# A change to a kernel

A Trainium2 kernel in raw Bass. Each change is traced through the code before it is run; then its result is given, and at the end why.

## The inputs

From the reference program:

~~~python
D_MODEL = 1024
BATCH = 1
SEQ = 512
DEPTH = 2
GRID_W = 64
CTX_LEN = 256
N_MIXERS = 2
N_CONV_LAYERS = (DEPTH + 1) // 2
N_NA_LAYERS = DEPTH // 2
CONV_WIDTH = 31
NA_HEADS = 16
NA_HEAD_DIM = D_MODEL // NA_HEADS
NA_KH = 8
NA_KW = 16
NA_KB_W = 2 * NA_KW
NA_NCB = GRID_W // NA_KW
D_FF = ((8 * D_MODEL // 3 + 127) // 128) * 128
FFN_CONV_WIDTH = 3
N_MOD = 6
RMS_EPS = 1e-6
LN_EPS = 1e-5
NEG_INF = -1e30
kernel_name = 'hybrid_conv_natten_dit_block'
_drawn_inputs = setup_inputs
def setup_inputs(seed: int = 0) -> dict:
    key = jax.random.key(seed)
    ks = iter(jax.random.split(key, 32))
    D, F = D_MODEL, D_FF
    def nrm(shape, s):
        return jax.random.normal(next(ks), shape, jnp.float32) * s
    def gain(shape):
        return 1.0 + nrm(shape, 0.05)
    return {
        'x': nrm((BATCH, SEQ, D), 1.0),
        'c': nrm((BATCH, D), 1.0),
        'ctx': nrm((BATCH, CTX_LEN, D), 1.0),
        'c_ctx': nrm((D,), 1.0),
        'mod_w': nrm((DEPTH, D, N_MOD * D), 0.5 * D ** -0.5),
        'mod_b': nrm((DEPTH, N_MOD * D), 0.02),
        'mix_pre_g': gain((DEPTH, D)),
        'mix_post_g': gain((DEPTH, D)),
        'ffn_pre_g': gain((DEPTH, D)),
        'ffn_post_g': gain((DEPTH, D)),
        'cv_w_pw1': nrm((N_CONV_LAYERS, D, 2 * D), D ** -0.5),
        'cv_b_pw1': nrm((N_CONV_LAYERS, 2 * D), 0.02),
        'cv_w_dw': nrm((N_CONV_LAYERS, CONV_WIDTH, D), CONV_WIDTH ** -0.5),
        'cv_b_dw': nrm((N_CONV_LAYERS, D), 0.02),
        'cv_ln_g': gain((N_CONV_LAYERS, D)),
        'cv_ln_b': nrm((N_CONV_LAYERS, D), 0.02),
        'cv_w_pw2': nrm((N_CONV_LAYERS, D, D), D ** -0.5),
        'cv_b_pw2': nrm((N_CONV_LAYERS, D), 0.02),
        'na_w_qkv': nrm((N_NA_LAYERS, D, 3 * D), D ** -0.5),
        'na_w_o': nrm((N_NA_LAYERS, D, D), D ** -0.5),
        'na_rpb': nrm((N_NA_LAYERS, NA_HEADS, 2 * NA_KH - 1, 2 * NA_KW - 1), 0.5),
        'ffn_w_up': nrm((DEPTH, D, 2 * F), D ** -0.5),
        'ffn_w_dw': nrm((DEPTH, FFN_CONV_WIDTH, F), FFN_CONV_WIDTH ** -0.5),
        'ffn_b_dw': nrm((DEPTH, F), 0.02),
        'ffn_w_down': nrm((DEPTH, F, D), F ** -0.5),
    }
def setup_inputs(seed=0):
    import zlib
    import numpy as np
    out = dict(_drawn_inputs(seed))
    spreads = {}
    factors = {'mix_pre_g': 2.71,
     'mix_post_g': 2.726,
     'ffn_post_g': 2.815,
     'cv_b_pw1': 8.0,
     'cv_b_dw': 3.941,
     'cv_ln_g': 2.868,
     'cv_ln_b': 7.479,
     'cv_b_pw2': 4.441,
     'ffn_b_dw': 7.896}
    for name, (base, spread) in spreads.items():
        noise = np.random.default_rng([zlib.crc32(name.encode()), seed]).standard_normal(out[name].shape)
        drawn = base * np.exp(spread * noise) if base else spread * noise
        out[name] = jnp.asarray(drawn.astype(out[name].dtype))
    for name, factor in factors.items():
        out[name] = (out[name] * factor).astype(out[name].dtype)
    return out
~~~

## The kernel

This version passes the check below. Parts that the changes do not touch are left out, as marked.

~~~python
from contextlib import ExitStack
import concourse.bass as bass
from concourse import mybir
F32 = mybir.dt.float32
F32R = mybir.dt.float32r
ALU = mybir.AluOpType
# ... lines 7 to 12 stand in the diff
LN_EPS = 1e-5
GRID_W, NA_KH, NA_KW = 64, 8, 16
KB_W = 2 * NA_KW
LAT, CTX = "lat", "ctx"
def col_starts():
    return [min(max(n * NA_KW - NA_KW // 2, 0), GRID_W - KB_W) for n in range(GRID_W // NA_KW)]
class Phase:
    def __init__(self, name, kind, side, iters, kts, src, ring=RING, lo="pool", acc_evacs=0, width=P):
        self.name, self.kind, self.side, self.iters, self.kts, self.src = name, kind, side, iters, kts, src
        self.ring, self.lo, self.acc_evacs = ring, lo, acc_evacs
        self.per, self.width = len(kts), width
        self.split = kind != "ada"
    def slot(self, j):
        return j % self.ring
def lay_out_counts(phases, evacs_before):
    blk = spl = 0
# ... lines 29 to 32 left out
    for ph in phases:
        ph.blk0, ph.spl0, ph.evac0 = blk, spl, evac
        ph.landed0, ph.user0, ph.reader0 = list(landed), list(user), list(reader)
# ... lines 36 to 46 left out
def build(nc, x, ctx, mod_w, cv_w_pw1, cv_w_pw2, na_w_qkv, na_w_o, ffn_w_up, ffn_w_down, na_rpb,
          vectors, ident_in, mask_in, out):
    L, D = x.shape
    C = ctx.shape[0]
    N = {LAT: L, CTX: C}
    KD = D // P
    F = ffn_w_down.shape[1]
    KF = F // P
    MOD = 6 * KD
    TAPS = vectors["cv_w_dw"].shape[0] // KD
    PADC = TAPS // 2
    HEAD_D = 64
    NB = GRID_W // NA_KW
    SCALE = HEAD_D ** -0.5
    RPB_ROWS, RPB_COLS = na_rpb.shape[2], na_rpb.shape[3]
    RPB_HEAD = RPB_ROWS * RPB_COLS
    HEADS = na_rpb.shape[1]
# ... lines 64 to 72 left out
    def w_cols(w, r0, kt, c, width=P):
        return w[r0:r0 + kt * P, ds(c, width)].rearrange("(k p) n -> p k n", p=P)
# ... lines 75 to 77 left out
    phases = {}
    def phase(name, kind, side, iters, kts, src, **kw):
        phases[name] = Phase(name, kind, side, iters, kts, src, **kw)
# ... lines 81 to 84 left out
    def add_pw1(name, side):
        phase(name, "glu", side, KD // 2, [KD] * 4,
              lambda it, j: w_cols(cv_w_pw1[0], 0, KD, it * (2 * P) + (j % 2) * D + (j // 2) * P),
              acc_evacs=2 * KD)
    def add_square(name, side, w):
        phase(name, "y", side, KD // 4, [KD] * 4,
              lambda it, j: w_cols(w, 0, KD, it * (4 * P) + j * P), acc_evacs=KD)
    def add_up(name, side, layer):
        phase(name, "up", side, KF // 2, [KD] * 4,
              lambda it, j: w_cols(ffn_w_up[layer], 0, KD, it * (2 * P) + (j % 2) * F + (j // 2) * P),
              acc_evacs=KF)
    def add_down(name, side, layer, lo="pool"):
        phase(name, "down", side, KD // 4, DOWN_K * 4,
              lambda it, j: w_cols(ffn_w_down[layer], DOWN_R[j % 3] * P, DOWN_K[j % 3],
                                   it * (4 * P) + (j // 3) * P), acc_evacs=KD, lo=lo)
    add_ada("ada0a", 0, 0, 2 * KD)
    add_pw1("pw1c", CTX)
    add_pw1("pw1l", LAT)
    add_ada("ada0b", 0, 2 * KD, 4 * KD)
    add_square("pw2c", CTX, cv_w_pw2[0])
    add_ada("ada1", 1, 0, 6 * KD)
    add_up("up0c", CTX, 0)
    add_square("pw2l", LAT, cv_w_pw2[0])
    add_down("down0c", CTX, 0)
# ... lines 109 to 115 stand in the diff
    INIT_EVACS = VT + 2 * KD
    order = list(phases.values())
    lay_out_counts(order, INIT_EVACS)
    following = {a.name: b for a, b in zip(order, order[1:])}
    stack = ExitStack()
    with stack:
        def sb(name, cols, dt=F32, on=stack):
            return on.enter_context(nc.sbuf_tensor(name, [P, cols], dt))
        def sem(name):
            return stack.enter_context(nc.semaphore(name))
        X = {LAT: sb("x_lat", KD * L), CTX: sb("x_ctx", KD * C)}
# ... lines 127 to 131 left out
        drv = sb("derived", 2 * 2 * 4 * KD)
        ident = sb("ident", P)
        ones = sb("ones", P)
        cond = sb("cond", 2 * KD)
        acc = {LAT: sb("feature_sum_lat", L), CTX: sb("feature_sum_ctx", C)}
        rowmax = [sb(f"row_max{i}", 1) for i in range(2)]
# ... lines 138 to 143 stand in the diff
            gate = [sb(f"gate{i}", L, on=g) for i in range(1)]
        with ExitStack() as g:
            sq = [sb(f"sq{i}", L, on=g) for i in range(2)]
        with ExitStack() as g:
            probs1, probsT1 = sb("probs1", 512, on=g), sb("probs_t1", 512, on=g)
        ada_row = [sb(f"ada_row{i}", P) for i in range(2)]
        keep = sb("scratch_room", 2 * L + 8)
        Hhi, Hlo, Yh, SQ = {}, {}, {}, {}
        for side in (LAT, CTX):
            with ExitStack() as g:
                Hhi[side] = sb(f"h_hi_{side}", KD * N[side], F32R, on=g)
                Hlo[side] = sb(f"h_lo_{side}", KD * N[side], F32R, on=g)
            with ExitStack() as g:
                Yh[side] = sb(f"y_{side}", KD * N[side], on=g)
                SQ[side] = sb(f"squares_{side}", KD * N[side], on=g)
            sb(f"h_room_{side}", 2 * KD * N[side])
        with ExitStack() as g:
            tok = sb("x_by_token", (L + C) // P * D, on=g)
            vec_rows = sb("vector_rows", VT * P, on=g)
            rpb_rows = sb("rpb_rows", RPB_HEAD, on=g)
            rpb_back = sb("rpb_backwards", RPB_HEAD, on=g)
        UW = {s: N[s] + 2 * PADC for s in N}
        with ExitStack() as g:
            U, V, Yb, Ghi, Glo = {}, {}, {}, {}, {}
# ... lines 168 to 173 left out
            with ExitStack() as h:
                U[CTX] = sb("u_ctx", KD * UW[CTX], on=h)
                V[CTX] = sb("v_ctx", KD * C, on=h)
                glu_a = [sb(f"glu_a{i}", L, on=h) for i in range(2)]
# ... lines 178 to 184 left out
        with ExitStack() as g:
# ... lines 186 to 191 left out
            bias = [sb(f"bias{i}", NB * 512, on=g) for i in range(2)]
# ... lines 193 to 202 left out
        bank = [stack.enter_context(nc.psum_tensor(f"bank{i}", [P, 512], F32)) for i in range(8)]
        STAT, RINV = bank[4], bank[6]
        SCORES = [[bank[5], bank[6]], [bank[0], bank[1]]]
        TURNED = [bank[7], bank[2]]
        ADA_T = [bank[5], bank[7]]
        table_dram = nc.dram_tensor("padded_rpb", (NA_KW + na_rpb.shape[1] * RPB_HEAD + NA_KW,), F32,
                                    kind="Internal").ap()
# ... lines 210 to 212 left out
        blk = sem("blk")
        evac = sem("evac")
        x_in, c_in, v_in, cst_in = sem("x_in"), sem("c_in"), sem("v_in"), sem("cst_in")
        rpb_in, pad_in, tab_in, mask_in_s = sem("rpb_in"), sem("pad_in"), sem("tab_in"), sem("mask_in")
        rpb_rev, rpb_out = sem("rpb_rev"), sem("rpb_out")
# ... lines 218 to 230 left out
        x_up = sem("x_up")
        y_sc = sem("y_sc")
        t_rdy = sem("t_rdy")
        h_hi = sem("h_hi")
        h_val = sem("h_val")
        h_lo = sem("h_lo")
# ... lines 237 to 242 stand in the diff
        gate_rdy = sem("gate_rdy")
        gate_t0 = sem("gate_t0")
        gate_cv = sem("gate_cv")
        gelu = sem("gelu")
        prod = sem("prod")
        g_hi = sem("g_hi")
        g_rdy = sem("g_rdy")
# ... lines 250 to 258 left out
        def vcol(name, i):
            return vec[:, ds(at[name] + i, 1)]
# ... lines 261 to 272 left out
        chains = {
# ... lines 274 to 285 left out
        for name, ch in chains.items():
# ... lines 287 to 301 left out
        def loop(eng, ph, body, cuts=(), hooks=None, inside=None):
            hooks, inside = hooks or {}, inside or {}
            edges = sorted({0, *cuts, ph.iters - 1, ph.iters})
            for a, b in zip(edges, edges[1:]):
# ... lines 306 to 311 left out
                else:
                    with eng.Fori(a, b) as it:
# ... lines 314 to 321 left out
        def _(sp):
            def load(ph, it, j, first):
                s = ph.slot(j)
                if first and j < ph.ring:
                    if ph.user0[s]:
                        who, n = ph.user0[s]
                        sp.wait_ge(w_lo if who == "lo" else blk, n)
                elif ph.split:
                    sp.wait_ge(w_lo, it * ph.per + (ph.spl0 + j - ph.ring + 1))
                else:
                    sp.wait_ge(blk, it * ph.per + (ph.blk0 + j - ph.ring + 1))
                kt = ph.kts[j]
                sp.dma_start(raw[s][:, 0:kt * ph.width].rearrange("p (k n) -> p k n", n=ph.width),
                             ph.src(it, j)).then_inc(w_in[s], 16)
# ... lines 336 to 351 stand in the diff
                        if ph.kind == "qkv" and j % 3 == 2:
                            tables(it, j // 3, first)
                body(0, True)
                if ph.iters > 2:
                    with sp.Fori(1, ph.iters) as it:
                        body(it, False)
                elif ph.iters == 2:
                    body(1, False)
            for j in range(L // P):
                for h in range(2):
                    sp.wait_ge(out_ev, h * 4 + j + 1)
                    sp.dma_start(out[j * P:(j + 1) * P, h * 512:(h + 1) * 512],
                                 final[:, j * D + h * 512:j * D + (h + 1) * 512]).then_inc(stored, 16)
            sp.wait_ge(stored, 16 * 2 * (L // P))
        @block.gpsimd
        def _(pool):
# ... lines 368 to 370 left out
            pool.memset(acc[CTX][:, 0:NA_KW], 0.0).then_inc(zeros_s, 1)
# ... lines 372 to 387 left out
            def lo_first(ph, prev):
                n = min(prev.ring, ph.ring) if prev.split and prev.lo == ph.lo else 0
                for j in range(n, ph.ring):
                    lo_of(ph, 0, j)
            def add_up(side, base, tile, src, waits):
                waits()
                pool.wait_ge(summed, tile + (base + 1))
                pool.tensor_tensor(acc[side][:, :], acc[side][:, :], src, ALU.add).then_inc(summed, 1)
            pool.wait_ge(evac, INIT_EVACS)
            pool.wait_ge(rpb_out, 16)
            for s in (LAT, CTX):
                pool.memset(U[s][:, :], 0.0).then_inc(glu, 1)
            pool.wait_ge(glu, 2)
            for name, prev in (("pw1c", "ada0a"), ("pw1l", "pw1c")):
                ph = phases[name]
                n, w = N[ph.side], UW[ph.side]
                g0 = 2 + (KD if name == "pw1l" else 0)
                lo_first(ph, phases[prev])
                def body(it, last):
                    for j in range(4):
                        if j % 2 == 1:
                            p = j // 2
                            pool.wait_ge(evac, it * 4 + (ph.evac0 + j + 1))
                            pool.tensor_tensor(U[ph.side][:, ds(it * (2 * w) + p * w + PADC, n)],
# ... lines 412 to 423 stand in the diff
                pool.wait_ge(stat, stat_read)
                pool.memset(acc[side][:, :], 0.0).then_inc(summed, 1)
                if ph.lo == "pool":
                    lo_first(ph, phases[prev])
                def body(it, last):
                    tiles = 0
                    for j in range(ph.per):
                        if ph.kind == "y" or j % 3 == 2:
                            t = tiles
                            add_up(side, base, it * 4 + t, sq[t % 2][:, 0:n],
# ... lines 434 to 438 left out
            def up_phase(name, prev):
                ph = phases[name]
                lo_first(ph, phases[prev])
                def body(it, last):
                    for j in range(ph.per):
                        lo_ahead(ph, it, j, last)
# ... lines 445 to 451 stand in the diff
            y_phase("down0c", "pw2l", chains["mix_c"].stat0 + 1)
            up_phase("up0l", "down0c")
            y_phase("down0l", "up0l", chains["mix_l"].stat0 + 1)
            ph = phases["qkv"]
            def head_bias(m, hp):
                if hp == 0:
                    pool.wait_ge(tab_in, m * 32 + 32)
                for n in range(NB):
                    run = table[0][:, hp * RUN:(hp + 1) * RUN]
                    rel = bass.AP(tensor=run.tensor, offset=run.offset + RUN - 1 - NA_KW - OFFS[n],
# ... lines 462 to 464 left out
                    ins = pool.tensor_tensor(
                        bias[hp][:, n * 512:n * 512 + 256].rearrange("p (k j) -> p k j", j=KB_W),
                        rel, mk, ALU.add)
                ins.then_inc(bias_rdy, 1)
            pool.wait_ge(blk, ph.blk0)
            for hp in range(2):
                pool.memset(bias[hp][:, :], 0.0).then_inc(bias_z, 1)
# ... lines 472 to 487 left out
            y_phase("down1", "up1", chains["att_l"].stat0 + 1)
        @block.scalar
        def _(act):
# ... lines 491 to 502 left out
            act.dma_start(tok[:, L // P * D:].rearrange("p (t d) -> p t d", d=D),
                          ctx.rearrange("(t p) d -> p t d", p=P)).then_inc(c_in, 16)
            act.dma_start(tok[:, 0:L // P * D].rearrange("p (t d) -> p t d", d=D),
                          x.rearrange("(t p) d -> p t d", p=P)).then_inc(x_in, 16)
            rpb_size = na_rpb.shape[1] * RPB_HEAD
            act.wait_ge(zeros_s, 1)
            for start in (0, NA_KW + rpb_size):
# ... lines 510 to 518 stand in the diff
                if first and j < ph.ring:
                    if ph.reader0[s]:
                        act.wait_ge(blk, ph.reader0[s])
                else:
                    act.wait_ge(blk, it * ph.per + (ph.blk0 + j - ph.ring + 1))
                act.activation(whi[s][:, 0:kt * P], raw[s][:, 0:kt * P], ACT.Copy).then_inc(w_hi, 1)
            def hi_ahead(ph, it, j, last):
                nj, nit, nph = j + ph.ring, it, ph
                if nj >= ph.per:
                    nj -= ph.per
                    if last:
                        nph, nit = following.get(ph.name), 0
                        if nph is None or not nph.split or nj >= nph.ring:
# ... lines 532 to 536 left out
            def hi_first(ph, prev):
                n = min(prev.ring, ph.ring) if prev.split else 0
                for j in range(n, ph.ring):
                    hi_of(ph, 0, j, True)
            def root(ch, stage, eps):
                act.wait_ge(stat, ch.stat0 + stage)
                act.activation(RINV[:, 0:ch.n], STAT[:, 0:ch.n], ACT.Sqrt, bias=eps,
                               scale=1.0 / D).then_inc(rms, 1)
            def square_of(ch, t, j):
                tile = ds(t * (2 * ch.n) + j * ch.n, ch.n)
# ... lines 547 to 550 left out
            def hi_h(ch, t, j):
                act.wait_ge(t_rdy, t * 2 + (ch.h0 + j + 1))
                tile = ds(t * (2 * ch.n) + j * ch.n, ch.n)
                act.activation(Hhi[ch.side][:, tile], SQ[ch.side][:, tile],
                               ACT.Identity, bias=mod[:, ds(t * 2 + (ch.pre[1] + j), 1)]).then_inc(h_hi, 1)
# ... lines 556 to 559 left out
                evs += 1
            act.wait_ge(evac, VT)
            act.activation(cond[:, :], vec[:, at["c"]:at["c"] + 2 * KD], ACT.Silu).then_inc(cond_s, 1)
            for side in (CTX, LAT):
                for k in range(KD):
                    act.wait_ge(turned, evs + 1)
# ... lines 566 to 571 stand in the diff
                    in_fori(square_of, chains[name])
            def glu_phase(name, prev):
# ... lines 574 to 580 stand in the diff
                        act.wait_ge(blk, it * 4 + (ph.blk0 + j + 1))
                        if j % 2 == 0:
                            act.wait_ge(glu, it * 2 + (g0 + p - 1))
                            act.activation(glu_a[p][:, 0:n], bank[j][:, 0:n], ACT.Identity,
                                           bias=vcol("cv_b_pw1", it * 2 + p)).then_inc(evac, 1)
                        else:
                            act.activation(glu_s[p][:, 0:n], bank[j][:, 0:n], ACT.Sigmoid,
                                           bias=vcol("cv_b_pw1", it * 2 + (KD + p))).then_inc(evac, 1)
                        hi_ahead(ph, it, j, last)
                loop(act, ph, body)
            def ada_phase(name, layer, m0, cuts=(), hooks=None):
                ph = phases[name]
                c0 = (layer * MOD + m0) // 4
                act.wait_ge(row_z, 2)
                def body(it, last):
                    for u in range(2):
                        act.wait_ge(blk, it * 8 + (ph.blk0 + 4 * u + 4))
                        for g in range(4):
                            r = slice(32 * g, 32 * g + 2)
                            ins = act.activation(ada_row[u][r, :], bank[u][r, 0:P], ACT.Copy)
                        ins.then_inc(row_out, 1)
                        act.wait_ge(ada_tr, it * 2 + (c0 + u + 1))
                        for i in range(4):
                            m = layer * MOD + m0 + 4 * u + i
                            cols = mod[:, ds(it * 8 + m, 2, step=2 * MOD)]
                            ins = act.activation(cols, ADA_T[u][:, 32 * i:32 * i + 2], ACT.Identity,
                                                 bias=vcol("mod_b", it * 8 + m))
                        ins.then_inc(ada_ev, 1)
                loop(act, ph, body, cuts, hooks)
            def ln_square(ch, t, j):
                i = 0 if ch.side == CTX else 1
                act.wait_ge(centred, t * 2 + (i * KD + j + 1))
                tile = ds(t * (2 * ch.n) + j * ch.n, ch.n)
                act.activation(SQ[ch.side][:, tile], V[ch.side][:, tile], ACT.Square).then_inc(x_sq, 1)
            def ln_silu(ch, t, j):
# ... lines 616 to 622 stand in the diff
                    for j in range(2):
                        f(ch, it - a, j)
                return step
            def in_fori(f, ch):
                with act.Fori(0, KD // 2) as t:
                    pairs_of(f, ch)(t)
            def y_phase(name, prev, steps=None):
                ph = phases[name]
                n, Y, q0 = N[ph.side], y_of[name], sum0[name]
                hi_first(ph, phases[prev])
                if ph.kind == "y" and prev.startswith("up"):
                    act.wait_ge(g_rdy, 1 + up_pairs0[prev] + KF)
                def body(it, last):
                    tiles = 0
                    for j in range(ph.per):
                        if ph.kind == "y" or j % 3 == 2:
                            t = tiles
                            tiles += 1
                            act.wait_ge(blk, it * ph.per + (ph.blk0 + j + 1))
                            act.wait_ge(summed, it * 4 + (q0 + t))
                            kw = {"bias": vcol("cv_b_pw2", it * 4 + t)} if name.startswith("pw2") else {}
# ... lines 644 to 650 left out
            def up_phase(name, prev, layer, cuts=(), hooks=None, inside=None):
                ph = phases[name]
                n, p0 = N[ph.side], up_pairs0[name]
                hi_first(ph, phases[prev])
                act.wait_ge(pads, 2 * (ups.index(name) + 1))
                def body(it, last):
                    for j in range(4):
                        p = j // 2
                        act.wait_ge(blk, it * 4 + (ph.blk0 + j + 1))
                        if j % 2 == 0:
                            act.wait_ge(gate_cv, it * 2 + (p0 + p + 1))
                            act.activation(gate_in[0][:, 1:n + 1], bank[j][:, 0:n], ACT.Copy).then_inc(gate_t0, 1)
                            act.wait_ge(g_rdy, it * 2 + (p0 + p + 1))
                            act.activation(gate[0][:, 0:n], bank[j][:, 0:n], ACT.Identity,
                                           bias=vcol("ffn_b_dw", it * 2 + (layer * KF + p)),
                                           scale=vcol("ffn_w_dw", it * 2 + ((layer * 3 + 1) * KF + p))
                                           ).then_inc(evac, 1)
                        else:
                            act.wait_ge(gate_cv, it * 2 + (p0 + p + 2))
# ... lines 670 to 673 left out
            def post_now(ch):
                root(ch, 1, RMS_EPS)
                if ch.pre:
                    in_fori(square_updated, ch)
            def pre_now(ch):
                root(ch, 2, RMS_EPS)
# ... lines 680 to 689 stand in the diff
                                                             in_fori(ln_silu, lc))})
            y_phase("pw2c", "ada0b")
            ada_phase("ada1", 1, 0, (1, 3, 4), {0: lambda: root(mc, 1, RMS_EPS),
                                             1: lambda: in_fori(square_updated, mc),
                                             3: lambda: root(mc, 2, RMS_EPS),
                                             4: lambda: in_fori(hi_h, mc)})
            up_phase("up0c", "ada1", 0, FFN_CUTS, {5: lambda: root(ll, 2, LN_EPS)},
                     {1: pairs_of(ln_square, ll, 1), 5: pairs_of(ln_silu, ll, 5)})
            y_phase("pw2l", "up0c")
            ml_steps = {(0, 2): [lambda: root(ml, 1, RMS_EPS)], (0, 11): [lambda: root(ml, 2, RMS_EPS)]}
            for k in range(KD // 2):
                ml_steps[0, 5 + k] = [lambda k=k: pairs_of(square_updated, ml)(k)]
                ml_steps[1, 3 + k] = [lambda k=k: pairs_of(hi_h, ml)(k)]
            y_phase("down0c", "pw2l", steps=ml_steps)
            up_phase("up0l", "down0c", 0, FFN_CUTS,
                     {1: lambda: root(fc, 1, RMS_EPS), 5: lambda: root(fc, 2, RMS_EPS)},
                     {1: pairs_of(square_updated, fc, 1), 5: pairs_of(hi_h, fc, 5)})
            y_phase("down0l", "up0l")
            act.wait_ge(blk, phases["qkv"].blk0)
# ... lines 709 to 713 left out
            def qkv_evac(m, q, b):
                act.wait_ge(blk, b(1))
# ... lines 716 to 719 left out
                act.wait_ge(blk, b(2))
                act.activation(kT[q][:, L:L + C], bank[2][:, 0:C], ACT.Copy).then_inc(kv_ev, 1)
                act.activation(kT[q][:, 0:L], bank[1][:, 0:L], ACT.Copy).then_inc(kv_ev, 1)
                yield 1
                act.wait_ge(blk, b(3))
# ... lines 725 to 779 left out
        def _(dve):
# ... lines 781 to 786 left out
            dve.memset(negmax[1][:, :], 0.0).then_inc(g_rdy, 1)
# ... lines 788 to 792 left out
            def gains(side, layer, kinds):
                for kind in kinds:
# ... lines 795 to 799 left out
                    dve.scalar_tensor_tensor(drv[:, d0:d0 + KD], mod[:, c0:c0 + KD],
                                             1.0 if kind in (0, 2) else 0.0, vec[:, v0:v0 + KD],
                                             ALU.add, ALU.mult).then_inc(mods, 1)
            dve.wait_ge(rpb_in, 16)
            dve.tensor_copy(rpb_back[0:HEADS, :], rpb_rows[0:HEADS, ::-1]).then_inc(rpb_rev, 1)
# ... lines 805 to 813 left out
            def update_pair(ch, t):
                n, s = ch.n, ch.side
                for j in range(2):
                    y = ch.Y[:, ds(t * (2 * n) + j * n, n)]
                    dve.scalar_tensor_tensor(y, y, drv[:, ds(t * 2 + (ch.gain + j), 1)], RINV[:, 0:n],
                                             ALU.mult, ALU.mult).then_inc(y_sc, 1)
                for j in range(2):
                    xk = X[s][:, ds(t * (2 * n) + j * n, n)]
                    dve.wait_ge(y_sc, t * 2 + (ch.up0 + j + 1))
                    dve.tensor_tensor(xk, xk, ch.Y[:, ds(t * (2 * n) + j * n, n)], ALU.add).then_inc(x_up, 1)
            def scale_pair(ch, t):
                n, s = ch.n, ch.side
                for j in range(2):
                    tile = ds(t * (2 * n) + j * n, n)
                    dve.scalar_tensor_tensor(SQ[s][:, tile], X[s][:, tile],
                                             drv[:, ds(t * 2 + (ch.pre[0] + j), 1)], RINV[:, 0:n],
                                             ALU.mult, ALU.mult).then_inc(t_rdy, 1)
            def lo_pair(ch, t):
                n, s = ch.n, ch.side
                for j in range(2):
                    tile = ds(t * (2 * n) + j * n, n)
                    dve.wait_ge(h_hi, t * 2 + (ch.h0 + j + 1))
                    dve.scalar_tensor_tensor(Hlo[s][:, tile], SQ[s][:, tile],
                                             mod[:, ds(t * 2 + (ch.pre[1] + j), 1)],
                                             Hhi[s][:, tile].bitcast(F32),
                                             ALU.add, ALU.subtract).then_inc(h_lo, 1)
# ... lines 840 to 842 left out
            def ln_centre_pair(ch, t):
                n, s = ch.n, ch.side
                for j in range(2):
                    v = V[s][:, ds(t * (2 * n) + j * n, n)]
                    dve.scalar_tensor_tensor(v, STAT[:, 0:n], -1.0 / D, v, ALU.mult, ALU.add).then_inc(centred, 1)
            def ln_scale_pair(ch, t):
                n, s = ch.n, ch.side
                for j in range(2):
                    v = V[s][:, ds(t * (2 * n) + j * n, n)]
                    dve.scalar_tensor_tensor(v, v, vcol("cv_ln_g", t * 2 + j), RINV[:, 0:n],
                                             ALU.mult, ALU.mult).then_inc(t_rdy, 1)
            def ln_lo_pair(ch, t):
                n, s = ch.n, ch.side
                i = 0 if s == CTX else 1
# ... lines 857 to 862 stand in the diff
                for f, ch in steps:
                    with dve.Fori(0, KD // 2) as t:
                        f(ch, t)
            def post_now(ch):
                recip(ch, 1)
                with dve.Fori(0, KD // 2) as t:
                    update_pair(ch, t)
            def pre_now(ch, stage=2):
                recip(ch, stage)
                in_fori((scale_pair, ch), (lo_pair, ch))
            pre_now(chains["in_c"], 1)
            pre_now(chains["in_l"], 1)
            def convolve(side, a, b):
                n, w = N[side], UW[side]
                g0, t0 = (2, 0) if side == CTX else (2 + KD, KD * (TAPS - 1))
                with dve.Fori(a, b) as t:
                    dve.wait_ge(glu, t * 2 + (g0 + 2))
                    for s in range(TAPS):
                        for j in range(2):
                            v = V[side][:, ds(t * (2 * n) + j * n, n)]
                            u = U[side][:, ds(t * (2 * w) + j * w + s, n)]
                            w_col = vcol("cv_w_dw", t * 2 + (s * KD + j))
                            if s == 0:
                                ins = dve.tensor_scalar(v, u, w_col, vcol("cv_b_dw", t * 2 + j), ALU.mult, ALU.add)
                            else:
                                dve.wait_ge(tap, t * (2 * (TAPS - 1)) + (t0 + 2 * s - 1 + j))
                                ins = dve.scalar_tensor_tensor(v, u, w_col, v, ALU.mult, ALU.add)
# ... lines 890 to 896 stand in the diff
            ln_first(lc, 0)
            in_fori((ln_centre_pair, lc))
            recip(lc, 1)
            in_fori((ln_scale_pair, lc), (ln_lo_pair, lc))
            convolve(LAT, 1, 2)
            dve.wait_ge(ada_ev, MOD // 4)
            for side in (CTX, LAT):
                for kind in (1, 2, 3):
                    gains(side, 0, (kind,))
            dve.wait_ge(mods, 8)
            mc, ml, fc, fl, al = (chains[k] for k in ("mix_c", "mix_l", "ffn_c", "ffn_l", "att_l"))
# ... lines 908 to 914 stand in the diff
                    gains(side, 1, (kind,))
            dve.wait_ge(mods, 16)
            def up_phase(name, layer, summed_before, cuts=(), hooks=None, inside=None):
                ph = phases[name]
                side, n, p0 = ph.side, N[ph.side], up_pairs0[name]
                dve.wait_ge(summed, summed_before)
                dve.memset(gate_in[0][:, 0:1], 0.0).then_inc(pads, 1)
                dve.memset(gate_in[0][:, n + 1:n + 2], 0.0).then_inc(pads, 1)
                dve.wait_ge(pads, 2 * (ups.index(name) + 1))
                def body(it, last):
                    for p in range(2):
                        gt = gate[0][:, 0:n]
                        m = it * 2 + p
# ... lines 928 to 934 stand in the diff
                        dve.wait_ge(gelu, it * 2 + (p0 + p + 1))
                        dve.wait_ge(blk, it * 4 + (ph.blk0 + 2 * p + 2))
                        dve.tensor_tensor(gt, gt, bank[2 * p + 1][:, 0:n], ALU.mult).then_inc(prod, 1)
                        dve.wait_ge(prod, it * 2 + (2 + p0 + p + 1))
                        hi = Ghi[side][:, ds(it * (2 * n) + p * n, n)]
                        dve.tensor_copy(hi, gt).then_inc(g_hi, 1)
                        dve.wait_ge(g_hi, it * 2 + (p0 + p + 1))
                        dve.tensor_tensor(Glo[side][:, ds(it * (2 * n) + p * n, n)], gt, hi.bitcast(F32),
                                          ALU.subtract).then_inc(g_rdy, 1)
# ... lines 944 to 960 left out
            def take_max(i, t):
# ... lines 962 to 971 left out
                dve.tensor_scalar(negmax[par][:, :], rowmax[par][:, :], -1.0, None, ALU.mult).then_inc(s_neg, 1)
            def normalise(i, t):
# ... lines 974 to 977 left out
                dve.tensor_scalar(probs[par][:, :], probs[par][:, :], rowinv[par][:, :], None,
                                  ALU.mult).then_inc(p_nrm, 1)
# ... lines 980 to 1000 left out
        def _(pe):
# ... lines 1002 to 1014 left out
            for side, s, t0 in ((CTX, c_in, L // P), (LAT, x_in, 0)):
                pe.wait_ge(s, 16)
                for k in range(KD):
                    b = own_bank()
                    for t in range(N[side] // P):
                        ins = pe.transpose(b[:, t * P:(t + 1) * P],
                                           tok[:, (t0 + t) * D + k * P:(t0 + t) * D + (k + 1) * P], ident[:, :])
                    ins.then_inc(turned, 1)
                    evs += 1
            def ada_phase(name, layer, m0, cuts=(), hooks=None):
# ... lines 1025 to 1027 left out
                def body(it, last):
                    for u in range(2):
                        for b in range(4):
                            j = 4 * u + b
                            s = ph.slot(j)
                            pe.wait_ge(w_in[s], it * 32 + (ph.landed0[s] + 16 * (j // ph.ring + 1)))
                            for i in range(2):
                                k = 2 * b + i
                                for g in range(4):
                                    c = i * CHUNK + g * P
                                    ins = pe.matmul(bank[u][32 * g:32 * g + 2, 0:P], cond[:, k:2 * KD:KD],
                                                    raw[s][:, c:c + P], start=(k == 0), stop=(k == KD - 1))
                            ins.then_inc(blk, 1)
# ... lines 1041 to 1043 left out
            def products(b, n, s, kts, hi, lo, k0, first, last, ready=None):
                for k in range(kts):
# ... lines 1046 to 1051 left out
                    ins = pe.matmul(b, wlo[s][:, w], hi[:, a], start=False, stop=(last and k == kts - 1))
# ... lines 1053 to 1055 left out
            def linear(name, ready, cuts=(), hooks=None):
# ... lines 1057 to 1059 left out
                def body(it, last):
                    for j in range(4):
# ... lines 1062 to 1066 left out
                        else:
                            pe.wait_ge(evac, it * 4 + (ph.evac0 + j - 3))
                            if name == "pw2l" and j % 2 == 1:
                                pe.wait_ge(prod, 2 + KF - 1 + j // 2)
                        at_first = isinstance(it, int) and (it, j) == (0, 0)
                        products(bank[j][:, 0:n], n, ph.slot(j), KD, hi, lo, 0, True, True,
                                 ready if at_first else None).then_inc(blk, 1)
                loop(pe, ph, body, (1, *cuts), hooks)
            def down(name, pairs0, steps=None):
# ... lines 1076 to 1078 left out
                def body(it, last):
                    for j in range(ph.per):
# ... lines 1081 to 1084 left out
                        products(bank[t][:, 0:n], n, ph.slot(j), DOWN_K[part], Ghi[ph.side], Glo[ph.side],
                                 DOWN_R[part], part == 0, part == 2,
                                 (g_rdy, 1 + pairs0) if (it, t) == (0, 0) else None).then_inc(blk, 1)
# ... lines 1088 to 1093 left out
            def stat_squares(ch):
                for k in range(KD):
                    pe.wait_ge(x_sq, ch.sq0 + k + 1)
                    ins = pe.matmul(STAT[:, 0:ch.n], ones[:, :], SQ[ch.side][:, k * ch.n:(k + 1) * ch.n],
                                    start=(k == 0), stop=(k == KD - 1))
                ins.then_inc(stat, 1)
# ... lines 1100 to 1131 left out
            def qkv_products(it, mj, first=False):
# ... lines 1133 to 1140 left out
                products(b0[0][:, 0:n1], n1, s[0], KD, Hhi[LAT], Hlo[LAT], 0, True, True,
                         ready).then_inc(blk, 1)
# ... lines 1143 to 1145 left out
                products(b0[2][:, 0:n2], n2, s[1], KD, Hhi[CTX], Hlo[CTX], 0, True, True).then_inc(blk, 1)
# ... lines 1147 to 1149 left out
                products(b0[2][:, n2:2 * n2], n2, s[2], KD, Hhi[CTX], Hlo[CTX], 0, True, True).then_inc(blk, 1)
            def turn_v(m, q, b):
# ... lines 1152 to 1156 left out
                for i in range(4 if b < 2 else 2):
                    ins = pe.transpose(bank[7][:, i * P:(i + 1) * P],
                                       vT[q][:, (4 * b + i) * P:(4 * b + i + 1) * P], ident[:, :])
                ins.then_inc(vt_tr, 1)
            def score(m, q, n, products_ahead=True):
# ... lines 1162 to 1165 left out
                for part in range(2):
                    for h in range(2):
# ... lines 1168 to 1171 left out
                        ins = pe.matmul(SCORES[n % 2][h][:, part * C:(part + 1) * C],
                                        qT[q][rows_, n * P:(n + 1) * P], keys, start=True, stop=True)
                        if part:
                            ins.then_inc(s_rdy, 1)
            def turn_p(m, t, products_ahead):
# ... lines 1177 to 1181 left out
                for i in range(4):
                    ins = pe.transpose(TURNED[t % 2][:, i * P:(i + 1) * P], probs[t % 2][:, i * P:(i + 1) * P],
                                       ident[:, :])
                ins.then_inc(pt_tr, 1)
            def weighted(m, q, n):
# ... lines 1187 to 1189 left out
                for i in range(4):
                    c = 2 * n + i if i < 2 else 2 * NB + i - 2
                    for h in range(2):
                        ins = pe.matmul(bank[4][h * HEAD_D:(h + 1) * HEAD_D, n * P:(n + 1) * P],
                                        vtok[q][:, c * P + h * HEAD_D:c * P + (h + 1) * HEAD_D],
                                        probsT[h][:, i * P:(i + 1) * P], start=(i == 0), stop=(i == 3))
                        if i == 3:
                            ins.then_inc(pv, 1)
# ... lines 1198 to 1228 left out
            for i in range(8):
                h, j = i // 4, i % 4
                pe.wait_ge(x_up, fin.up0 + 4 * (h + 1))
                pe.wait_ge(evac, phases["down1"].evac0 + KD)
                if i >= 4:
                    pe.wait_ge(out_ev, i - 3)
                for k in range(4):
                    kk = 4 * h + k
                    ins = pe.transpose(bank[i % 4][:, k * P:(k + 1) * P],
                                       X[LAT][:, kk * L + j * P:kk * L + (j + 1) * P], ident[:, :])
                ins.then_inc(out_tr, 1)
# ... lines 1240 to 1242 left out
def kernel(**inputs):
# ... lines 1244 to 1248 left out
    def give(name, a):
        arrays[f"in_{name}"] = a
        return nc.dram_tensor(f"in_{name}", a.shape, F32, kind="ExternalInput").ap()
# ... lines 1252 to 1271 left out
~~~

## The check

Each version is built for the chip and then run in the instruction-level simulator with its race detector on. The run must end, and the outputs must be finite and agree with the reference within bounds. A version can fail by a data race, a semaphore race, a deadlock, NaN or inf, wrong values, a read of memory that it has not written, or a refusal by the build. The simulator fills memory that was never written with NaN and refuses most reads of bytes that still belong to an earlier tile.

## Change 1, to the kernel above

~~~diff
--- before.py
+++ after.py
@@ -7,6 +7,7 @@
 ACT = mybir.ActivationFunctionType
 ds = bass.ds
 P = 128
+POOL_CONV = 2
 RING = 4
 NEG_INF = -1e30
 RMS_EPS = 1e-6
@@ -109,7 +110,7 @@
     add_up("up0l", LAT, 0)
     add_down("down0l", LAT, 0)
     phase("qkv", "qkv", LAT, KD // 2, [KD] * 6,
-          lambda it, j: w_cols(na_w_qkv[0], 0, KD, it * (2 * P) + (j % 3) * D + (j // 3) * P), ring=2)
+          lambda it, j: w_cols(na_w_qkv[0], 0, KD, it * (2 * P) + (j % 3) * D + (j // 3) * P), ring=3)
     add_square("o", LAT, na_w_o[0])
     add_up("up1", LAT, 1)
     add_down("down1", LAT, 1)
@@ -138,6 +139,7 @@
         negmax = [sb(f"neg_max{i}", 1) for i in range(2)]
         rowsum = [sb(f"row_sum{i}", 1) for i in range(2)]
         spacer, negmax_credit = sb("spacer", 1), sb("credit", 1)
+        pool_spacer = sb("pool_spacer", 1)
         rowinv = [sb(f"row_inv{i}", 1) for i in range(2)]
         with ExitStack() as g:
             gate_in = [sb(f"gate_in{i}", L + 2, on=g) for i in range(1)]
@@ -237,6 +239,8 @@
         glu = sem("glu")
         tap = sem("tap")
         conv = sem("conv")
+        pool_conv = sem("pool_conv")
+        pool_tap = sem("pool_tap")
         centred = sem("centred")
         summed = sem("summed")
         pads = sem("pads")
@@ -336,16 +340,16 @@
             def tables(it, j, first):
                 if not (first and j == 0):
                     sp.wait_ge(bias_rdy, it * 4 + 2 * j)
+                else:
+                    sp.wait_ge(rpb_out, 16)
+                    sp.wait_ge(pad_in, 32)
+                    sp.wait_ge(g_rdy, 1 + 2 * KF)
+                    sp.wait_ge(blk, phases["qkv"].blk0)
                 for hp in range(2):
                     src = bass.AP(tensor=table_dram.tensor, offset=it * (4 * RPB_HEAD) + (2 * j + hp) * RPB_HEAD,
                                   ap=[[RPB_COLS, P // NA_KW], [1, NA_KW], [1, RUN]])
                     sp.dma_start(table[0][:, hp * RUN:(hp + 1) * RUN], src).then_inc(tab_in, 16)
             for ph in order:
-                if ph.kind == "qkv":
-                    sp.wait_ge(rpb_out, 16)
-                    sp.wait_ge(pad_in, 32)
-                    sp.wait_ge(g_rdy, 1 + 2 * KF)
-                    sp.wait_ge(blk, ph.blk0)
                 def body(it, first):
                     for j in range(ph.per):
                         load(ph, it, j, first)
@@ -412,12 +416,37 @@
                                                glu_a[p][:, 0:n], glu_s[p][:, 0:n], ALU.mult).then_inc(glu, 1)
                         lo_ahead(ph, it, j, last)
                 loop(pool, ph, body)
+            taps_done = 0
+            def convolve(m):
+                nonlocal taps_done
+                w = UW[LAT]
+                v = V[LAT][:, m * L:(m + 1) * L]
+                for s in range(TAPS):
+                    u = U[LAT][:, m * w + s:m * w + s + L]
+                    if s == 0:
+                        pool.tensor_scalar(v, u, vcol("cv_w_dw", m), vcol("cv_b_dw", m), ALU.mult,
+                                           ALU.add).then_inc(pool_tap, 1)
+                        taps_done += 1
+                        continue
+                    scaled = glu_a[s % 2][:, 0:L]
+                    pool.tensor_scalar(scaled, u, vcol("cv_w_dw", s * KD + m), 1.0, ALU.mult,
+                                       ALU.mult).then_inc(pool_tap, 1)
+                    pool.wait_ge(pool_tap, taps_done + 1)
+                    ins = pool.tensor_tensor(v, v, scaled, ALU.add)
+                    ins.then_inc(pool_tap, 1)
+                    taps_done += 2
+                pool.wait_ge(pool_tap, taps_done)
+                pool.memset(pool_spacer[:, :], 0.0).then_inc(pool_conv, 1)
             def conv_sums(side, name, c0):
                 base = sum0[name]
                 pool.memset(acc[side][:, :], 0.0).then_inc(summed, 1)
-                with pool.Fori(0, KD) as m:
+                by_dve = KD if side == CTX else KD - POOL_CONV
+                with pool.Fori(0, by_dve) as m:
                     add_up(side, base, m, V[side][:, ds(m * N[side], N[side])],
                            lambda: pool.wait_ge(conv, m + (c0 + 1)))
+                for m in range(by_dve, KD):
+                    add_up(side, base, m, V[side][:, m * N[side]:(m + 1) * N[side]],
+                           lambda: pool.wait_ge(pool_conv, m - by_dve + 1))
             def y_phase(name, prev, stat_read):
                 ph = phases[name]
                 side, n, base = ph.side, N[ph.side], sum0[name]
@@ -445,7 +474,9 @@
                 loop(pool, ph, body)
             pool.wait_ge(pad_in, 32)
             conv_sums(CTX, "conv_c", 0)
+            convolve(KD - 2)
             y_phase("pw2c", "ada0b", chains["ln_c"].stat0 + 1)
+            convolve(KD - 1)
             conv_sums(LAT, "conv_l", KD)
             up_phase("up0c", "ada1")
             y_phase("pw2l", "up0c", chains["ln_l"].stat0 + 1)
@@ -510,9 +541,6 @@
                 act.dma_start(table_dram[start:start + NA_KW].rearrange("(a n) -> a n", a=1),
                               acc[CTX][0:1, 0:NA_KW]).then_inc(pad_in, 16)
             act.dma_start(rpb_rows[0:HEADS, :], na_rpb[0].rearrange("h a b -> h (a b)")).then_inc(rpb_in, 16)
-            act.wait_ge(rpb_rev, 1)
-            act.dma_start(table_dram[NA_KW:NA_KW + rpb_size].rearrange("(h n) -> h n", n=RPB_HEAD),
-                          rpb_back[0:HEADS, :]).then_inc(rpb_out, 16)
             def hi_of(ph, it, j, first):
                 s, kt = ph.slot(j), ph.kts[j]
                 act.wait_ge(w_in[s], it * (16 * ph.per // ph.ring) + (ph.landed0[s] + 16 * (j // ph.ring + 1)))
@@ -566,6 +594,9 @@
                     act.activation(X[side][:, k * N[side]:(k + 1) * N[side]], bank[evs % 4][:, 0:N[side]],
                                    ACT.Copy).then_inc(evac, 1)
                     evs += 1
+            act.wait_ge(rpb_rev, 1)
+            act.dma_start(table_dram[NA_KW:NA_KW + rpb_size].rearrange("(h n) -> h n", n=RPB_HEAD),
+                          rpb_back[0:HEADS, :]).then_inc(rpb_out, 16)
             def input_squares():
                 act.wait_ge(evac, INIT_EVACS)
                 for name in ("in_c", "in_l"):
@@ -574,7 +605,8 @@
                 ph = phases[name]
                 n = N[ph.side]
                 g0 = 2 + (KD if name == "pw1l" else 0)
-                hi_first(ph, phases[prev])
+                if prev:
+                    hi_first(ph, phases[prev])
                 def body(it, last):
                     for j in range(4):
                         p = j // 2
@@ -616,7 +648,6 @@
                 act.wait_ge(t_rdy, t * 2 + (ch.h0 + j + 1))
                 bcol = vcol("cv_ln_b", t * 2 + j)
                 tile = ds(t * (2 * ch.n) + j * ch.n, ch.n)
-                act.activation(Hhi[ch.side][:, tile], V[ch.side][:, tile], ACT.Silu, bias=bcol).then_inc(h_hi, 1)
                 act.activation(V[ch.side][:, tile], V[ch.side][:, tile], ACT.Silu, bias=bcol).then_inc(h_val, 1)
             def pairs_of(f, ch, a=0):
                 def step(it):
@@ -680,10 +711,12 @@
                 in_fori(hi_h, ch)
             mc, ll, ml, fc, fl, al = (chains[k] for k in ("mix_c", "ln_l", "mix_l", "ffn_c", "ffn_l", "att_l"))
             ada_phase("ada0a", 0, 0, hooks={1: input_squares})
-            for name in ("in_c", "in_l"):
-                root(chains[name], 1, RMS_EPS)
-                in_fori(hi_h, chains[name])
-            glu_phase("pw1c", "ada0a")
+            root(chains["in_c"], 1, RMS_EPS)
+            in_fori(hi_h, chains["in_c"])
+            hi_first(phases["pw1c"], phases["ada0a"])
+            root(chains["in_l"], 1, RMS_EPS)
+            in_fori(hi_h, chains["in_l"])
+            glu_phase("pw1c", None)
             glu_phase("pw1l", "pw1c")
             lc = chains["ln_c"]
             ada_phase("ada0b", 0, 2 * KD, (2,), {2: lambda: (in_fori(ln_square, lc), root(lc, 2, LN_EPS),
@@ -857,6 +890,10 @@
                 for j in range(2):
                     tile = ds(t * (2 * n) + j * n, n)
                     dve.wait_ge(h_val, t * 2 + (i * KD + j + 1))
+                    dve.tensor_copy(Hhi[s][:, tile], V[s][:, tile]).then_inc(h_hi, 1)
+                for j in range(2):
+                    tile = ds(t * (2 * n) + j * n, n)
+                    dve.wait_ge(h_hi, t * 2 + (ch.h0 + j + 1))
                     dve.tensor_tensor(Hlo[s][:, tile], V[s][:, tile], Hhi[s][:, tile].bitcast(F32),
                                       ALU.subtract).then_inc(h_lo, 1)
             def in_fori(*steps):
@@ -890,7 +927,7 @@
                             ins.then_inc(conv if s == TAPS - 1 else tap, 1)
             def ln_first(ch, i):
                 dve.wait_ge(stat, ch.stat0 + 1)
-                dve.wait_ge(conv, KD + 2 if i == 0 else 2 * KD)
+                dve.wait_ge(conv, KD + 2 if i == 0 else 2 * KD - POOL_CONV)
             convolve(CTX, 0, KD // 2)
             lc, ll = chains["ln_c"], chains["ln_l"]
             convolve(LAT, 0, 1)
@@ -908,7 +945,7 @@
             post_now(mc)
             convolve(LAT, 2, 3)
             pre_now(mc)
-            convolve(LAT, 3, 4)
+            dve.wait_ge(pool_conv, POOL_CONV)
             dve.wait_ge(ada_ev, 2 * MOD // 4)
             for side in (CTX, LAT):
                 for kind in (0, 1, 2, 3):
@@ -928,7 +965,7 @@
                         dve.wait_ge(evac, it * 2 + (ph.evac0 + p + 1))
                         dve.scalar_tensor_tensor(gt, gate_in[0][:, 0:n], vcol("ffn_w_dw", m + layer * 3 * KF),
                                                  gt, ALU.mult, ALU.add).then_inc(tap, 1)
-                        dve.wait_ge(tap, it * 2 + (2 * KD * (TAPS - 1) + p0 + p + 1))
+                        dve.wait_ge(tap, it * 2 + ((2 * KD - POOL_CONV) * (TAPS - 1) + p0 + p + 1))
                         dve.scalar_tensor_tensor(gt, gate_in[0][:, 2:n + 2],
                                                  vcol("ffn_w_dw", m + (layer * 3 + 2) * KF),
                                                  gt, ALU.mult, ALU.add).then_inc(gate_cv, 1)
~~~

### Trace

1. The diff in order.
   - `POOL_CONV = 2` is added.
   - qkv goes from `ring=2` to `ring=3`.
   - `pool_spacer` (one column) and the semaphores `pool_conv` and `pool_tap` are added.
   - SP's four waits move from the head of qkv into the first `tables` call.
   - Pool gains `convolve(m)`, writing `V[LAT]`, `glu_a` and `pool_spacer`. `conv_sums` splits into 6 DVE tiles and 2 Pool tiles. Two `convolve` calls are added.
   - The `rpb_out` DMA moves after the X evacuations.
   - `glu_phase` gets an optional `prev`, and `hi_first(pw1c)` moves before in_l's root.
   - The `Hhi` write of `ln_silu` moves to DVE `tensor_copy` in `ln_lo_pair`.
   - DVE drops `convolve(LAT, 3, 4)` for a `pool_conv` wait. The conv bound becomes 14 and the tap base 14*30.

2. Ring 3 counts. With `per` 6, each slot gets 2 loads a trip, and `16 * ph.per // ph.ring` = 32 agrees. From down0l (ring 4, per 12), nj = j+4-12 gives 0..3, and nj = 3 is rejected by `nj >= nph.ring`. `hi_first` then has range(3,3), which is empty. From qkv into "o", nj gives 0..2 and `hi_first` adds j = 3. Every o block is split once. In qkv, load j = 3 waits `w_lo` for block 0, which holds the same slot 0. `RING` is 4, so slot 2 exists.

3. Can the deeper lookahead deadlock with the table DMAs? SP's order is 0,1,2,T0,3,4,5,T1,0',1',2',T2. While blocks 0, 1, 2 are processed, the lookahead wants 3, 4, 5, all ahead of T1. T1 waits `bias_rdy` 2, the first pair's bias. The lookahead from block 3 wants 0', behind T1, by which time the first pair's bias can be built. The next set, from 0', wants 3' behind T2, needing `bias_rdy` 4. The exact Pool interleave (lines 472 to 487) is left out. The printed order leaves first-set products independent of T1, so no cycle shows.

4. Do the moved SP waits uncover anything? Before T0 the same four waits still run, and `table` is what they protect. Loads 0..2 only touch `raw`, each guarded by `user0`. `blk >= qkv.blk0` needs only earlier phases, whose loads are already issued. This closes.

5. `rpb_out` moved later. `rpb_rev` comes from DVE, and the old code reached it with ACT stopped before its evacuations, so DVE needs nothing later from ACT. Pool still waits `rpb_out` 16 before the U memsets that reuse the token region. ACT's first `glu_a` write waits `glu` 1, incremented after that wait. The order holds.

6. `hi_first(pw1c, ada0a)` earlier: n = 0 as ada0a is not split, so j = 0..3. It needs w_in of pw1c, loaded once ada0a's blocks are consumed; ACT has finished ada0a. `glu_phase("pw1c", None)` skips the duplicate. `w_hi` still gets four increments.

7. Pool reads `U[LAT]` tile 6, written by its own glu product (increments 17 and 18 for tiles 6 and 7). No `glu` wait stands in `convolve`. Is the write complete? `conv_sums(CTX)` comes between: its acc memset increments `summed` after those products, and `add_up` waits on that value. The Trainium skill's GPSIMD page says a core starts the next instruction when it has finished its share, and that the increment comes only when all eight cores are done. So the `summed` wait also covers the older products.

8. The Pool tap chain, m = 6. s=0: tap becomes 1. s=1: scale into `glu_a[1]` gives 2, wait 2, add gives 3. s=2: `glu_a[0]`, 4, wait 4, add 5. s=3 rewrites `glu_a[1]`, last read by add 3, which the wait for 4 covered. At s=30 the add gives 61, and `wait_ge(pool_tap, 61)` precedes the spacer memset. The second call starts at 61 and ends at 122. The second spacer write follows waits past the first. Only Pool increments `pool_tap`.

9. Values and bounds. The weight is `s * KD + m`, matching DVE's `t * 2 + (s * KD + j)`. The last u slice ends at 30+512 = 542 = UW, inside its tile. Scaling by 1.0 afterwards changes nothing. All operands are fp32 SBUF; `vec` was covered by `evac >= INIT_EVACS`.

10. Is `glu_a` free in time? ACT's last `glu_a` write precedes evac increments Pool waited for. Which tensors reuse that space (lines 178 to 184) is left out. If `Ghi[CTX]` does, DVE writes it only after `pool_conv` 2. Whether the y buffer of pw2c overlaps `glu_a` cannot be settled from printed lines.

11. DVE counts. Convolutions of LAT run t = 0, 1, 2: conv = 8+6 = 14 = 2*KD-2. Taps are 240+180 = 420 = 14*30, the new base for up phases. Pool waits conv 9..14 for m = 0..5, then pool_conv 1 and 2. `ln_first(…, 0)` still has 8+2 = 10.

12. Cycle test. DVE waits `pool_conv` 2; Pool reaches `convolve(7)` after the pw2c sums. Those sums need ACT evacuations and ADA0b work, all complete before DVE passes `post_now(mc)`. Pool's conv wait for 14 needs `convolve(LAT, 2, 3)`, issued before DVE's new wait. No loop.

13. `h_hi` now has two incrementing engines. Before ln_c, DVE's `lo_pair` for in_l waited ACT's last increment. Within ln_c, DVE increments and waits its own, reading V after `h_val`. ACT's next `hi_h` (mc) waits `t_rdy` from a DVE scale issued after all ln_c waits. The same holds for ln_l between mix_c and mix_l. `Hhi` writes are also safe against pw1 readers: CTX through glu, LAT through pool_conv. The copy to float32r rounds as the `Ghi` copy does.

14. V[LAT] tiles 6 and 7 reach DVE's centring through `pool_conv` 2, with Pool's acc read ordered by `summed` and `stat`.

15. Weighing. The riskiest new access is Pool's read of `U[LAT]` and its scratch in `glu_a`; the `summed` wait closes the first and the `pool_tap` waits close the self-reuse. The unprinted overlap of `glu_a` and the unprinted qkv scheduling remain as doubt. No fault follows from the printed lines, so a pass is expected.

Verdict before the run: it passes the check (chance of passing: 77 in 100).

### Result

The version passed the check.

## Why change 1 passed

A near version deadlocked:

~~~text
DeadlockException: Deadlock detected!
simulate(): machine quiescent with 8 timeline(s) still parked — deadlock:
  Core 0: DVE waits for an instruction of its own.
  The program has branches, so an instruction said to be still to come may never run.
  Core 0: DVE is stuck at I-6578 (TensorScalarPtr, kernel.py:969): tap (Sem138) is 421 and must be >= 481. DVE I-6587 (TensorScalarPtr, kernel.py:966) would add 1, but comes 5 instructions after this wait, on the same engine; 22 more instructions would add to it.
[cut]
~~~

From that version to this one:

~~~diff
--- before.py
+++ after.py
@@ -966,5 +966,5 @@
                         dve.scalar_tensor_tensor(gt, gate_in[0][:, 0:n], vcol("ffn_w_dw", m + layer * 3 * KF),
                                                  gt, ALU.mult, ALU.add).then_inc(tap, 1)
-                        dve.wait_ge(tap, it * 2 + (2 * KD * (TAPS - 1) + p0 + p + 1))
+                        dve.wait_ge(tap, it * 2 + ((2 * KD - POOL_CONV) * (TAPS - 1) + p0 + p + 1))
                         dve.scalar_tensor_tensor(gt, gate_in[0][:, 2:n + 2],
                                                  vcol("ffn_w_dw", m + (layer * 3 + 2) * KF),
~~~

The easiest thing to break is a count that lies far from the moved work. In `convolve`, DVE adds to `tap` 30 times per tile, because the last of the 31 taps increments `conv` instead. The passing kernel before the change ran 16 tiles on DVE, which gave 480. Now DVE convolves 8 CTX tiles and 6 LAT tiles, which gives 240 + 180 = 420. The two tiles on Pool count on `pool_tap`, a different semaphore.

The up phases use the same `tap`. The line `dve.wait_ge(tap, it * 2 + ((2 * KD - POOL_CONV) * (TAPS - 1) + p0 + p + 1))` starts from 420, so the first gate's wait is 421, exactly what its own first tap supplies.

The near version kept `2 * KD * (TAPS - 1)`. Its message has `tap` at 421 and needing 481. The missing 60 are the two tiles' 30 each, and the next increment stands behind the wait on DVE itself. The deciding rule comes from the code and the message: a wait cannot be met by increments that follow it on its own queue.

The other counts moved too. `ln_first` asks for `conv` 14, Pool waits for `conv` 9 to 14, and `pool_conv` 2 orders Pool's tiles before DVE's centring.

The trace in hindsight. Step 11 decided it: it recounted `conv` to 14 and `tap` to 420, matching the new base, though it did not spell out the first wait of 421. Step 12's cycle test and step 8's `pool_tap` count (61, then 122) support it. 

Step 3 left Pool's interleave in qkv open, and step 10 left open which tensors share the space of `glu_a`. Both rested on left-out lines. The pass settles them for the simulated run: no deadlock, race or stale read was reported. A chip run is not run.

To carry over. When part of a loop moves to another engine with its own semaphore, recount every later wait on the old semaphore, including waits in other phases whose base is computed from the old trip count.
